# A change to a kernel

A Trainium2 kernel in raw Bass for eight cores. Each change is traced through the code before it is run; then its result is given, and at the end why.

## The inputs

From the reference program:

~~~python
D_MODEL = 1024
BATCH = 4
SEQ = 4096
DEPTH = 1
D_MIX = 2 * D_MODEL
D_POOL = D_MIX // 2
D_MLSTM = D_MIX - D_POOL
POOL_WINDOWS = (2, 4, 8, 16)
N_POOL_GROUPS = len(POOL_WINDOWS)
POOL_GROUP_DIM = D_POOL // N_POOL_GROUPS
N_HEADS = 4
HEAD_DIM = D_MLSTM // N_HEADS
QKV_BLOCK = 4
N_QKV_BLOCKS = D_MLSTM // QKV_BLOCK
CONV_WIDTH = 5
CHUNK = 128
N_DIRS = 2
EPS = 1e-6
NEG_INF = -1e30
def setup_inputs(seed: int = 0) -> dict:
    key = jax.random.key(seed)
    ks = jax.random.split(key, 20)
    nrm = jax.random.normal
    f32 = jnp.float32
    x = nrm(ks[0], (BATCH, SEQ, D_MODEL), f32)
    norm_in_g = 1.0 + 0.1 * nrm(ks[1], (DEPTH, D_MODEL), f32)
    w_in = nrm(ks[2], (DEPTH, D_MODEL, 2 * D_MIX), f32) * D_MODEL ** -0.5
    pool_w = nrm(ks[3], (DEPTH, N_POOL_GROUPS, POOL_GROUP_DIM, POOL_GROUP_DIM), f32) * POOL_GROUP_DIM ** -0.5
    pool_scale = 1.0 + 0.1 * nrm(ks[4], (DEPTH, D_POOL), f32)
    conv_w = nrm(ks[5], (DEPTH, CONV_WIDTH, D_MLSTM), f32) * CONV_WIDTH ** -0.5
    conv_b = 0.01 * nrm(ks[6], (DEPTH, D_MLSTM), f32)
    w_q = nrm(ks[7], (DEPTH, N_QKV_BLOCKS, QKV_BLOCK, QKV_BLOCK), f32) * QKV_BLOCK ** -0.5
    w_k = nrm(ks[8], (DEPTH, N_QKV_BLOCKS, QKV_BLOCK, QKV_BLOCK), f32) * QKV_BLOCK ** -0.5
    w_v = nrm(ks[9], (DEPTH, N_QKV_BLOCKS, QKV_BLOCK, QKV_BLOCK), f32) * QKV_BLOCK ** -0.5
    w_gates = nrm(ks[10], (DEPTH, N_DIRS, 3 * D_MLSTM, 2 * N_HEADS), f32) * (3 * D_MLSTM) ** -0.5
    b_i = 0.1 * nrm(ks[11], (DEPTH, N_DIRS, N_HEADS), f32)
    b_f = jnp.linspace(3.0, 6.0, N_HEADS, dtype=f32) + 0.1 * nrm(ks[12], (DEPTH, N_DIRS, N_HEADS), f32)
    b_gates = jnp.concatenate([b_i, b_f], axis=-1)
    mh_norm_w = 1.0 + 0.1 * nrm(ks[13], (DEPTH, D_MLSTM), f32)
    skip_w = 1.0 + 0.1 * nrm(ks[14], (DEPTH, D_MLSTM), f32)
    w_out = nrm(ks[15], (DEPTH, D_MIX, D_MODEL), f32) * D_MIX ** -0.5
    norm_out_g = 1.0 + 0.1 * nrm(ks[16], (D_MODEL,), f32)
    return {"x": x, "norm_in_g": norm_in_g, "w_in": w_in, "pool_w": pool_w, "pool_scale": pool_scale,
            "conv_w": conv_w, "conv_b": conv_b, "w_q": w_q, "w_k": w_k, "w_v": w_v,
            "w_gates": w_gates, "b_gates": b_gates, "mh_norm_w": mh_norm_w, "skip_w": skip_w,
            "w_out": w_out, "norm_out_g": norm_out_g}
~~~

## The kernel

This version passes the check below. Parts that the changes do not touch are left out, as marked.

~~~python
import numpy as np
import concourse.bass as bass
import concourse.mybir as mybir
from concourse.bass_utils import run_bass_kernel_spmd
F32 = mybir.dt.float32
BF16 = mybir.dt.bfloat16
AF = mybir.ActivationFunctionType
ALU = mybir.AluOpType
D = 1024
SEQ = 4096
NOWN = 2048
EPS = 1e-6
POOL_WINDOWS = (2, 4, 8, 16)
BAND_AT = [0, 130, 262, 398]
BAND_END_AT = [542, 671, 801, 933]
N_BAND = 1072
N_TPE = 9
def merged(*lists):
    placed = []
    for n, elements in enumerate(lists):
        total = sum(w for w, _ in elements) or 1.0
        at = 0.0
        for j, (w, steps) in enumerate(elements):
            placed.append((at / total, n, j, steps))
            at += w
    placed.sort(key=lambda p: p[:3])
    return [s for p in placed for s in p[3]]
def x_list(tiles):
    out = []
    for x in tiles:
        turn = [("xT", x), ("uTd" if x % 2 else "uTa", x)] if x < N_TPE else [("xtr", x)]
        out.append((1.0, ([("xstat", 5)] if x == 5 else []) + [("xn", x)] + ([("xdma", x + 3)] if 5 <= x + 3 < 32 else [])))
        ahead = [("xstat", x + 1)] if x + 1 < 32 and x != 4 else []
        out.append((1.0, turn + ahead + ([("utst", x // 4)] if x % 4 == 3 and x >= 15 else [])))
    return out
def pace(name, i):
    if name == "px":
        return ("mx", 1 + i // 4, 1 + 2 * (i % 4))
    if name == "pz":
        return ("mx", 3 + i // 4, 1 + 2 * (i % 4))
    if name == "mz":
        return ("conv", 7, i)
    return ("U", 0, 28 + i // 4, i % 4)
WO_ROWS = (12, 13, 14, 15, 9, 10, 11, 0, 1, 2, 3)
def paced(steps, names):
    behind = {}
    for name, n in names:
        for i in range(n):
            behind.setdefault(pace(name, i), []).append(("wld", name, i))
    return [s for st in steps for s in [st] + behind.get(st, [])]
def a_list(b):
    out = [(0.0, [("edge", 0)] if b == 0 else [("halo", b)] + ([("edge", 7)] if b == 7 else []))]
    if b == 0:
        for cc in range(8):
            out.append((2.0, [("mx", 0, cc), ("mxh", cc)]))
            if cc >= 1:
                out.append((1.1, [("conv", 0, cc - 1)]))
        out.append((1.1, [("conv", 0, 7)]))
        return out
    for cc in range(8):
        out.append((1.7, [("mx", b, cc)]))
    for cc in range(8):
        out.append((1.1, [("conv", b, cc)]))
    if b >= 4:
        out.append((0.0, [("cst", b)]))
        for cc in range(8):
            out.append((0.25, [("q", b, cc)]))
        out.append((0.0, [("qst", b)]))
    return out
def kv_list(T):
    return [(0.5, ([("ct", T)] if T < 16 else []) + [("vt", T, 0)]), (0.5, [("vt", T, 1), ("va1", T)] + ([("vrst", T)] if T >= 16 else []))]
def scan_list(d, T, kv=()):
    upd = T != (31 if d == 0 else 16)
    out = [(0.6, [("S", 0, T), ("srst", T), ("ctst", T)])] + list(kv) if d == 0 else []
    def u(h):
        return [("U", d, T, h), ("X", d, T, h)] if upd else []
    def cb(h):
        return [("cb", d, T, h)] if upd else []
    def ev(h):
        return [("hf", T, h)] if d == 0 else [("ho", T, h)]
    out.append((0.8, [("B", d, T, 0)]))
    out.append((1.4, [("dn", d, T, 0)] + u(0)))
    out.append((1.4, ev(0) + ev(1) + cb(0) + u(1)))
    out.append((0.8, cb(1) + [("B", d, T, 1)]))
    out.append((1.4, [("dn", d, T, 1)] + u(2)))
    out.append((1.4, ev(2) + ev(3) + cb(2) + u(3)))
    out.append((0.1, cb(3) + ([("hfst", T)] if d == 0 and T < 30 else [])))
    return out
def b_list(b):
    out = [(2.0, ([("ct", T) for T in range(4 * b, 4 * b + 4)] if b >= 4 else []) + [("gate", b), ("gb1", b)]), (3.5, [("gexp", b), ("gln", b)])]
    if b < 4:
        out += [(2.0, [("suf", b)]), (0.8, [("gc", b), ("gz", b)]), (1.0, [("gx", b)])]
        for T in range(4 * b, 4 * b + 4):
            out += kv_list(T)
        out.append((0.8, []))
        for h in range(4):
            out.append((1.0, [("UU", b, h), ("X1", b, h)] + ([("cb", 0, 15, h)] if b == 3 else [])))
        return out
    out += [(0.8, [("gc", b), ("gz", b)]), (1.0, [("gx", b)])]
    out += kv_list(4 * b)
    for T in range(4 * b, 4 * b + 4):
        out += scan_list(0, T, kv_list(T + 1) if T % 4 != 3 else ())
    return out
def px_elements(T):
    return [(1.75, [("px", T, 0)]), (1.75, [("px", T, 1)])]
def bulk_list(p):
    first, second = px_elements(2 * p + 1), px_elements(2 * p) if p >= 8 else []
    if p == 15:
        return first + second + [(1.75, [("mz", p, j)] + ([("wld", "wo2")] if j == 3 else [])) for j in range(4)]
    out = first + [(1.75, [("pz", p + 1, 0)]), (1.75, [("pz", p + 1, 1)])]
    out += [(0.35, [("band", p + 1, 0)]), (1.75, [("pz", p + 1, 2)]), (0.35, [("band", p + 1, 1)]), (1.75, [("pz", p + 1, 3)])]
    if p == 7:
        return out + [(0.35, [("band", 8, 2)]), (0.35, [("band", 8, 3)])]
    out += [(0.0, [("ldu", p - 1)]), (0.35, [("band", p + 1, 2)]), second[0], (0.35, [("band", p + 1, 3)]), second[1]]
    return out + [(1.75, [("mz", p, j)]) for j in range(4)]
LENGTH = {"mx": 1.73, "conv": 1.08, "q": 0.25, "gate": 1.6, "gc": 0.7, "vt": 0.22, "S": 0.45, "B": 0.67, "U": 0.25,
          "px": 1.73, "pz": 1.75, "mz": 1.75, "band": 0.35}
def needs(st):
    if st[0] == "mx":
        b = st[1]
        return [("xtr", min(4 * b + 4, 31))] + ([("vt", 4 * b - 5, 1), ("gate", b - 2)] if b >= 6 else [])
    if st[0] == "conv" and st[1] >= 6:
        return [("S", 0, 4 * st[1] - 5)]
    if st[0] == "q" and st[1] >= 6:
        return [("B", 0, 4 * st[1] - 5, 1)]
    if st[0] == "gate":
        return [("conv", st[1], 7)]
    if st[0] == "ct":
        return [("conv", st[1] // 4, 7)] + ([("U", 0, st[1] - 4, 3)] if st[1] >= 20 else [])
    if st[0] == "S":
        return [("q", st[2] // 4, 7)]
    return []
def scan_blocks(bulk):
    def spread(start, length, elements):
        total, at, out = sum(w for w, _ in elements), 0.0, []
        for w, steps in elements:
            out.append((start + length * at / total, steps))
            at += w
        return out
    scan, gates, fill, tiles = [], [], [], []
    for i in range(4):
        b = 4 + i
        gates += spread(i - 0.25, 0.2, [(1.0, [("ct", 4 * b + n) for n in range(3)] + [("gate", b), ("gb1", b)]), (1.0, [("gexp", b), ("gln", b)]),
                                        (1.0, [("gc", b), ("gz", b)]), (1.0, [("gx", b)])])
        elements = [(0.0, [("ct", 4 * b + 3)])] + kv_list(4 * b)
        for T in range(4 * b, 4 * b + 4):
            elements += scan_list(0, T, kv_list(T + 1) if T % 4 != 3 else ())
        scan += spread(i, 1.0, elements)
        if i < 3:
            fill += spread(i - 0.2, 1.0, a_list(b + 1))
        if i < 2:
            tiles += spread(i - 0.2, 1.0, x_list([x for x in range(4 * b + 9, 4 * b + 13) if x < 32]))
    fill += spread(2.8, 1.2, [(0.0, [("ldu", 14)])] + bulk_list(15)[:4] + bulk[:7])
    del bulk[:7]
    bulk[:0] = bulk_list(15)[4:]
    out, placed, now, pd, bb, state = [], set(("xtr", x) for x in range(25)) | set(("vt", x, 1) for x in range(16)), 0.0, 0.0, 0.0, {}
    placed |= set(("conv", 4, cc) for cc in range(8)) | set(("q", 4, cc) for cc in range(8))
    def ready(st):
        if st[0] == "U":
            return max(pd, state.get(("vt", st[2]), 0.0))
        if st[0] == "B":
            return max(bb, state.get((0, st[2] - 1, 2 * st[3] + 1), 0.0), state.get(("vt", st[2]), 0.0), state.get(("S", st[2]), 0.0))
        if st[0] == "gc":
            return state.get(("gate", st[1]), 0.0)
        if st[0] == "vt":
            return state.get(("gc", st[1] // 4), 0.0)
        return 0.0
    def first(steps):
        return next((st for st in steps if st[0] in LENGTH), None)
    def allowed(steps):
        return all(n in placed for st in steps for n in needs(st))
    while scan or gates or fill or tiles:
        heads = sorted((q[0][0], n) for n, q in enumerate((scan, fill, gates, tiles)) if q and allowed(q[0][1]))
        n = heads[0][1]
        queue = (scan, fill, gates, tiles)[n]
        if n in (0, 2) and first(queue[0][1]) and ready(first(queue[0][1])) > now:
            n = next((m for _, m in heads if m == 1 or m == 0 and n == 2 and not ready(first(scan[0][1]) or ("none",)) > now), n)
        steps = (scan, fill, gates, tiles)[n].pop(0)[1]
        for st in steps:
            if st[0] in LENGTH:
                now = max(now, ready(st)) + LENGTH[st[0]]
            if st[0] == "U":
                pd = now + 1.7
                state[st[1:]] = now + 2.8
            elif st[0] == "B":
                bb = now + 2.4
            elif st[0] == "vt" and st[2] == 1:
                state["vt", st[1]] = now + 2.0
            elif st[0] == "S":
                state["S", st[2]] = now + 1.5
            elif st[0] in ("gate", "gc"):
                state[st] = now + (5.0 if st[0] == "gate" else 2.0)
            placed.add(st)
        out += steps
    return out
def fa_list(T):
    return [(2.5, [("bn", T)]), (2.0, [("rs", T)]), (0.5, [("nm", T)]), (2.5, [("hn", T)]), (0.5, [("sct", T)]),
            (1.5, [("hT", T), ("ymt", T)]), (5.0, [("ym", T)])]
def fb_list(T):
    return [(3.5, [("wo", T, 0), ("oo", T, 0)]), (4.5, [("wo", T, 1), ("oo", T, 1)]), (1.5, [("osq", T)]), (1.0, [("os", T)]),
            (1.0, [("outt", T), ("outst", T)])]
def fold_lists(b):
    if b == 0:
        return [(0.3, [("bdt", i)]) for i in range(32)] + [(0.3, [("fold", cc)]) for cc in range(8)] + [(0.3, [("foldev",)])]
    if b == 1:
        return [(1.5, [("aq", h), ("aqev", h)]) for h in range(2)] + [(0.5, [("ldpw",)])]
    if b == 2:
        return [(1.0, [("pws", g)]) for g in range(4)]
    if b == 3:
        return [(1.0, [("pfold", i)]) for i in range(16)]
    return []
def order():
    steps = [("xdma", x) for x in range(5)] + [("cd", 0), ("xstat", 0), ("cd", 1)]
    for x in range(5):
        steps += [s for _, e in x_list([x]) for s in e] + {0: [("cd", 2)], 1: [("cd", 3)], 2: [("wld", "mx"), ("cd", 4)]}.get(x, [])
    for b in range(5):
        steps += merged(a_list(b), b_list(b - 1) if b > 0 else [], x_list([x for x in range(4 * b + 5, 4 * b + 9) if x < 32]),
                        fold_lists(b))
    bulk = []
    for p in range(14, 6, -1):
        bulk += bulk_list(p)
    steps += scan_blocks(bulk)
    share = sum(w for w, _ in bulk) / 16
    steps = paced(steps, (("px", 8), ("pz", 8), ("mz", 8), ("out", len(WO_ROWS))))
    steps += [("ldx", 30), ("ldx", 29)]
    for T in range(31, 15, -1):
        if T >= 17:
            steps += [("ldc", T - 1), ("ldqv", T - 1)]
        if T == 30:
            steps += [("ldx", 31)]
        if 16 <= T <= 28:
            steps += [("ldx", T)]
        if T == 30:
            steps += [("ldh", 29)]
        if 17 <= T <= 29:
            steps += [("ldh", T - 1)]
        part, w = [], 0.0
        while bulk and (w + bulk[0][0] / 2 <= share * 1.001 or T == 16):
            part.append(bulk.pop(0))
            w += part[-1][0]
        steps += merged(scan_list(1, T) + ([(6.0, [])] if T <= 17 else []), fa_list(T + 1) if T < 31 else [], fb_list(T + 2) if 16 < T < 30 else [], part)
    steps += merged(fa_list(16) + [(3.0, [])], fb_list(18) + fb_list(17)) + [s for _, e in fb_list(16) for s in e]
    return steps
def mm_drain(st):
    kind = st[0]
    return {"xT": ("dve", "uTd") if kind == "xT" and st[1] % 2 else ("act", "uTa"), "mx": ("act", "mx"),
            "conv": ("act", "conv"), "q": ("dve", "q"), "gate": ("dve", "gb1"), "gc": ("act", "gx"), "vt": ("dve", "vt"), "S": ("dve", "SR"), "px": ("act", "px"),
            "pz": ("act", "pz"), "mz": ("act", "mz"), "band": ("dve", "band"), "hT": ("dve", "ymt"), "wo": ("dve", "oo"),
            "aq": ("dve", "aqev"), "pfold": ("act", "pfold")}.get(kind)
class Plan:
    def __init__(self, steps):
        self.steps = steps
        self.nth, self.total = {}, {}
        self.use, self.freed = {}, {"mm": [], "pd": [], "bb": []}
        for st in steps:
            self.total[st[0]] = self.total.get(st[0], 0) + 1
            assert st not in self.nth, st
            self.nth[st] = self.total[st[0]]
            if st[0] == "S":
                self.nth[("SR",) + st[1:]] = self.nth[st]
            kind = st[0]
            if kind == "fold" and st[1] == 0:
                self.take("pd", ("fold",), "dve", ("foldev",))
            elif mm_drain(st):
                engine, drain = mm_drain(st)
                self.take("mm", st, engine, (drain,) + st[1:])
            elif kind == "UU":
                self.take("pd" if st[2] % 2 == 0 else "bb", st, "dve", ("X1",) + st[1:])
            elif kind == "U":
                self.take("pd", st, "dve", ("X",) + st[1:])
            elif kind == "B" and st[1] == 0:
                self.take("bb", st, "act", ("hf", st[2], 2 * st[3] + 1))
            elif kind == "B":
                self.take("bb", st, "dve", ("ho", st[2], 2 * st[3] + 1))
    def take(self, ring, st, engine, drain):
        self.use[st] = len(self.freed[ring])
        self.freed[ring].append((engine, drain))
class Lane:
    def __init__(self, name, eng, sems, plan):
        self.name, self.eng, self.sems, self.plan = name, eng, sems, plan
        self.seen = {}
    def wait_ge(self, sem, n):
        if n > self.seen.get(sem, 0):
            self.eng.wait_ge(self.sems[sem], n)
            self.seen[sem] = n
    def after(self, engine, *step):
        self.wait_ge(engine + "_" + step[0], self.plan.nth[step])
class Sems(dict):
    def __init__(self, nc):
        super().__init__()
        self.nc = nc
    def __missing__(self, name):
        self[name] = self.nc.alloc_semaphore(name="s_" + name)
        return self[name]
class K:
    pass
def bank_free(pe, ring, depth, st):
    u = pe.plan.use[st]
    if u >= depth:
        engine, drain = pe.plan.freed[ring][u - depth]
        pe.after(engine, *drain)
def mm(lane, k, *st):
    return k.MM[lane.plan.use[st] % 4]
def build_program():
    nc = bass.Bass("TRN2", target_bir_lowering=False)
    k = K()
    def din(name, shape, dt=F32):
        return nc.dram_tensor(name, shape, dt, kind="ExternalInput").ap()
    k.xl = din("xl", [SEQ, D])
    k.w_in = din("w_in", [D, 4 * D])
    k.w_pxT = din("w_pxT", [D, D])
    k.w_out = din("w_out", [2 * D, D])
    k.pool_w = din("pool_w", [1024, 256])
    k.w4 = din("w4", [128, 32 * 4])
    k.wg = din("wg", [128, 24 * 16])
    k.small = din("small", [128, 80])
    k.bmask = din("bmask", [128, 128])
    k.bcast = din("bcast", [128, 3 * D])
    k.cst = din("cst", [128, 4 * 128])
    k.ident = din("ident", [128, 128])
    k.bands = din("bands", [128, N_BAND])
    k.out = nc.dram_tensor("out", [NOWN, D], F32, kind="ExternalOutput").ap()
    def dscr(name, shape, dt):
        return nc.dram_tensor(name, shape, dt, kind="Internal").ap()
    k.UT_s = dscr("UT_s", [4, 128, 2, 8, 256], BF16)
    k.UT15_s = dscr("UT15_s", [128, 8, 128], BF16)
    k.C_s = dscr("C_s", [4, 128, 4096], BF16)
    k.Q_s = dscr("Q_s", [4, 128, 4096], BF16)
    k.CT_s = dscr("CT_s", [16, 128, D], BF16)
    k.SR_s = dscr("SR_s", [16, 128, 512], BF16)
    k.VAR_s = dscr("VAR_s", [16, 128, 1028], BF16)
    k.HF_s = dscr("HF_s", [16, 128, D], F32)
    at = [16512]
    def area(size):
        o = at[0]
        at[0] += (size + 31) // 32 * 32
        return o
    def sb(name, shape, dt, offset):
        return nc.alloc_sbuf_tensor_at("sb_" + name, shape, dt, offset=offset)
    def fresh(name, shape, dt):
        n = 1
        for s in shape[1:]:
            n *= s
        return sb(name, shape, dt, area(n * (4 if dt == F32 else 2)))
    o_wmx = area(16384)
    k.WMX = sb("w_mx", [128, 8, D], BF16, o_wmx)
    k.WMZ = sb("w_mz", [128, 8, D], BF16, o_wmx)
    k.WPX = fresh("w_px", [128, 8, D], BF16)
    k.WPZ = fresh("w_pz", [128, 8, D], BF16)
    k.CST = fresh("cst", [128, 3 * 128], F32)
    k.IDB = fresh("idb", [128, 128], BF16)
    k.G_OUT = fresh("g_out", [128, D], F32)
    k.BND = fresh("bnd", [128, N_BAND], BF16)
    k.SM = fresh("sm", [128, 80], F32)
    k.GA = fresh("ga", [128, 16, 8], F32)
    k.GF = fresh("gf", [128, 16, 8], F32)
    k.GD = fresh("gd", [128, 16, 8], F32)
    k.W1 = fresh("w1", [128, 4, 4], F32)
    k.DB = fresh("db", [128, 4], F32)
    k.ZG = fresh("zg", [128, 4, 16], F32)
    k.EX = fresh("ex", [128, 4, 8], F32)
    k.SPL = fresh("spl", [128, 4, 8], F32)
    k.SUF = fresh("suf", [128, 5, 4], F32)
    k.ZW = fresh("zw", [128, 4, 8], F32)
    k.MH = fresh("mh", [128, 4], F32)
    k.SSR = fresh("ssr", [128, 16], F32)
    k.SS = fresh("ss", [128, 8], F32)
    k.DN = fresh("dn", [128, 8], F32)
    k.BS = fresh("bs", [128, 4, 6], F32)
    k.MV = fresh("mv", [128, 4, 2], F32)
    k.RS = fresh("rs", [128, 12], F32)
    k.CS = [fresh(f"cs{h}", [128, 2, 257], F32) for h in range(4)]
    k.ST = [fresh(f"st{i}", [128, 4, 128], BF16) for i in range(2)]
    k.SR = fresh("sr", [128, 4, 128], BF16)
    k.JUNK = fresh("junk", [128, D], BF16)
    o_cb, o_hf = area(4 * 2 * 1056), area(12352)
    k.CB = [[sb(f"cb{i}_{h}", [128, 2, 257], BF16, o_cb + (i * 4 + h) * 1056) for h in range(4)] for i in range(2)]
    k.HF = [sb(f"hf{i}", [128, D], F32, o_hf + i * 4096) for i in range(2)]
    k.VAR = [sb(f"var{i}", [128, 4, 257], BF16, o_hf + 8192 + i * 2080) for i in range(2)]
    k.HF3 = [k.HF[1], k.HF[0], sb("hf3_2", [128, D], F32, o_hf + 8192)]
    k.BDT = sb("bdt", [128, 24, 128], F32, o_cb)
    k.WG = sb("wg", [128, 24, 16], F32, o_cb + 12288)
    k.W4 = sb("w4", [128, 32, 4], F32, o_cb + 13824)
    k.BMASK = sb("bmask", [128, 32, 4], F32, o_cb + 14336)
    k.LS = sb("ls", [128, 128], F32, o_cb + 20288)
    k.PWF = sb("pwf", [128, 8, 256], F32, o_cb)
    k.SCL = sb("scl", [128, D], F32, o_cb + 8192)
    k.PWS = sb("pws", [128, 8, 256], BF16, o_cb + 12288)
    o = area(18944)
    k.G_IN = sb("g_in", [128, D], F32, o)
    k.CD = sb("cd", [128, 40, 128], BF16, o + 4096)
    k.AQ = sb("aq", [128, 8, 128], BF16, o + 14336)
    k.BDV = sb("bdv", [128, 8, 128], BF16, o + 16384)
    k.WF = sb("wf", [128, 16, 16], BF16, o + 18432)
    k.SPZ = [sb(f"spz{i}", [128, 2, 256], BF16, o + i * 1024) for i in range(2)]
    o_gin = o
    k.PX = [sb(f"px{i}", [128, D], BF16, o + 4096 + i * 2048) for i in range(5)]
    k.HN = sb("hn", [128, D], BF16, o + 14336)
    k.CT3 = [sb("ct3_0", [128, D], BF16, o + 16384)]
    o = area(33280)
    k.UT = [sb(f"ut{i}", [128, 8, 528], BF16, o + i * 8448) for i in range(2)]
    k.XT = [sb(f"xt{i}", [128, D], F32, o + 16896 + i * 4096) for i in range(3)]
    k.XN = [sb(f"xn{i}", [128, D], BF16, o + 29184 + i * 2048) for i in range(2)]
    k.WO = sb("w_out", [128, 16, D], BF16, o)
    o = area(16512)
    k.MXT = [sb(f"mxt{i}", [128, 8, 516], BF16, o + i * 8256) for i in range(2)]
    k.UTP = [sb(f"utp{i}", [128, 8, 256], BF16, o + i * 4096) for i in range(2)]
    o_oo2 = o + 8256
    k.TT = sb("tt", [128, 8, 128], F32, o + 12352)
    o = area(16384)
    k.CTB = [sb(f"ctb{i}", [128, 4, 8, 128], BF16, o + i * 8192) for i in range(2)]
    k.SMZ = [sb(f"smz{i}", [128, 8, 256], BF16, o + i * 4096) for i in range(2)]
    k.CT3.append(sb("ct3_1", [128, D], BF16, o_gin + 2048))
    k.C3 = [sb(f"c3_{i}", [128, 8, 128], BF16, o + 8192 + i * 2048) for i in range(3)]
    o = area(16384)
    k.QTB = [sb(f"qtb{i}", [128, 4, 8, 128], BF16, o + i * 8192) for i in range(2)]
    k.Q3 = [sb(f"q3_{i}", [128, 8, 128], BF16, o + 8192 + i * 2048) for i in range(2)]
    k.YM = [sb(f"ym{i}", [128, 8, 128], BF16, o + 12288 + i * 2048) for i in range(2)]
    k.WPXT = sb("w_pxt", [128, 8, D], BF16, o)
    o_yp = o
    o = area(8192)
    k.XT += [sb(f"xt{i}", [128, D], F32, o + (i - 3) * 4096) for i in (3, 4)]
    k.CT = [sb(f"ct{i}", [128, D], BF16, o + i * 2048) for i in range(4)]
    k.OO = [sb(f"oo{i}", [128, D], F32, o + i * 4096) for i in range(2)] + [sb("oo2", [128, D], F32, o_oo2)]
    o = area(8320)
    k.VAF = [sb(f"vaf{i}", [128, 4, 257], BF16, o + i * 2080) for i in range(4)]
    k.VA3 = [sb(f"va3_{i}", [128, 4, 257], BF16, o + 4096 + i * 2080) for i in range(2)]
    k.YPT = [sb(f"ypt{i}", [128, 8, 256], BF16, o_yp + i * 4096) for i in range(2)] + [sb("ypt2", [128, 8, 256], BF16, o)]
    k.MM = [nc.alloc_psum_tensor(f"ps_mm{i}", [128, 512], F32) for i in range(4)]
    k.BB = nc.alloc_psum_tensor("ps_bb", [128, 2, 512], F32)
    k.PD = nc.alloc_psum_tensor("ps_pd", [128, 2, 512], F32)
    k.LF, k.LR, k.ONES = [k.CST[:, i * 128:(i + 1) * 128] for i in range(3)]
    k.CONVB, k.WN, k.SKIP, k.CW, k.GBIAS = k.SM[:, 0:8], k.SM[:, 8:16], k.SM[:, 16:24], k.SM[:, 24:64], k.SM[:, 64:80]
    sems = Sems(nc)
    plan = Plan(order())
    sp_program(Lane("sp", nc.sync, sems, plan), k)
    pool_program(Lane("pool", nc.gpsimd, sems, plan), k)
    act_program(Lane("act", nc.scalar, sems, plan), k)
# ... lines 439 to 443 left out
def nth_of(T, ring):
    return len([t for t in range(16, T + 1) if t % ring == T % ring])
def sp_program(sp, k):
    s, e = sp.sems, sp.eng
    for kind, *a in sp.plan.steps:
# ... lines 449 to 479 left out
        elif kind == "cst":
            b = a[0]
            sp.after("act", "conv", b, 7)
            e.dma_start(out=k.C_s[b - 4, :, :].rearrange("p (t c q) -> p t c q", c=8, q=128),
                        in_=k.CTB[b % 2][:, :, :, :]).then_inc(s[f"cst{b % 2}"], 16)
# ... lines 485 to 489 left out
        elif kind == "ct":
            T = a[0]
            sp.after("act", "conv", T // 4, 7)
            if T < 4:
                sp.after("dve", "xn", 4)
# ... lines 495 to 498 left out
        elif kind == "ctst":
            T = a[0]
            sp.wait_ge(f"ct{T % 4}", 16 * (T // 4 + 1))
            e.dma_start(out=k.CT_s[T - 16, :, :], in_=k.CT[T % 4][:]).then_inc(s[f"ctst{T % 4}"], 16)
        elif kind == "srst":
            T = a[0]
            sp.after("dve", "SR", 0, T)
            e.dma_start(out=k.SR_s[T - 16, :, :].rearrange("p (h t) -> p h t", t=128), in_=k.SR[:, :, :]).then_inc(s["srst"], 16)
        elif kind == "vrst":
            T = a[0]
# ... lines 509 to 512 left out
        elif kind == "hfst":
            T = a[0]
            sp.after("act", "hf", T, 3)
            e.dma_start(out=k.HF_s[T - 16, :, :], in_=k.HF[T % 2][:]).then_inc(s[f"hfst{T % 2}"], 16)
        elif kind == "ldpw":
# ... lines 518 to 520 left out
            e.dma_start(out=k.G_OUT[:], in_=k.bcast[:, D:2 * D]).then_inc(s["c_gout"], 16)
        elif kind == "ldu":
            p = a[0]
            if p >= 13:
                sp.after("pe", "conv", 6, 7)
                sp.after("pe", "gate", 6)
                sp.after("pe", "vt", 27, 1)
                sp.after("pool", "halo", 7)
            if p <= 12:
                sp.after("pe", "pz", p + 2, 3)
                sp.after("pe", "mz", p + 2, 3)
            if p == 7:
                sp.wait_ge("utst1", 16)
                e.dma_start(out=k.UTP[1][:, :, 128:256], in_=k.UT15_s[:, :, :]).then_inc(s["ldu1"], 16)
            else:
                b = p // 2
                sp.wait_ge(f"utst{b % 2}", {4: 32, 5: 48, 6: 64, 7: 80}[b])
                e.dma_start(out=k.UTP[p % 2][:, :, :], in_=k.UT_s[b - 4, :, p % 2, :, :]).then_inc(s[f"ldu{p % 2}"], 16)
        elif kind == "ldc":
            T = a[0]
# ... lines 541 to 549 left out
        elif kind == "ldqv":
            T = a[0]
# ... lines 552 to 569 left out
        elif kind == "ldh":
            T = a[0]
# ... lines 572 to 581 left out
        elif kind == "ldx":
            T = a[0]
# ... lines 584 to 589 left out
            elif T == 29:
                sp.after("pe", "vt", 31, 1)
                sp.after("pe", "gate", 7)
                sp.after("pe", "conv", 7, 7)
            else:
                sp.wait_ge(f"outst{T % 3}", 16 * ldx_nth(T + 3))
            e.dma_start(out=k.OO[T % 3][:], in_=k.xl[T * 128:(T + 1) * 128, :]).then_inc(s[f"ldx{T % 3}"], 16)
        elif kind == "outst":
            T = a[0]
            sp.after("dve", "outt", T)
            e.dma_start(out=k.out[(T - 16) * 128:(T - 15) * 128, :], in_=k.OO[T % 3][:]).then_inc(s[f"outst{T % 3}"], 16)
def ct_free(lane, T):
    if T < 20:
        lane.after("pe", "UU", T // 4 - 1 if T < 16 else 3, 3)
    else:
        lane.after("pe", "U", 0, T - 4, 3)
        lane.wait_ge(f"ctst{T % 4}", 16 * ((T - 4) // 4 - 3))
def c_of(lane, k, T):
    if T == 31:
        lane.after("act", "conv", 7, 7)
        return k.CTB[1][:, 3, :, :]
    lane.wait_ge(f"ldc{T % 3}", 16 * (ldx_nth(T) - (1 if T % 3 == 1 else 0)))
    return k.C3[T % 3]
def qv_of(lane, k, T):
    if T == 31:
        lane.after("dve", "q", 7, 7)
        lane.after("dve", "vt", 31, 1)
        lane.after("pool", "va1", 31)
        lane.after("dve", "SR", 0, 31)
        lane.wait_ge("ct3", 128)
        return k.QTB[1][:, 3, :, :], k.VAR[1], k.CT[3], k.SR
    lane.wait_ge(f"ldqv{T % 2}", 64 * ((31 - T) // 2 + (1 - T % 2)))
    return k.Q3[T % 2], k.VA3[T % 2], k.CT3[T % 2], k.ST[T % 2]
def ldx_nth(T):
    return len([t for t in range(T, 32) if t % 3 == T % 3])
def xt_of(x):
    return x if x in (3, 4) else x % 3
def xt_nth(x):
    return len([t for t in range(x + 1) if xt_of(t) == xt_of(x)])
def wait_turned(lane, x):
    if x < N_TPE:
        lane.after(*(("dve", "uTd", x) if x % 2 else ("act", "uTa", x)))
    else:
        lane.wait_ge(f"tr{x % 2}", 16 * sum(2 if t % 4 == 0 else 1 for t in range(N_TPE + (x - N_TPE) % 2, x + 1, 2)))
def wait_u(lane, x):
    wait_turned(lane, x)
    if x >= 1:
        wait_turned(lane, x - 1)
def pool_program(pool, k):
# ... lines 639 to 646 left out
    for kind, *a in pool.plan.steps:
# ... lines 648 to 663 left out
        elif kind == "edge":
            if a[0] == 0:
                e.memset(k.MXT[0][:, :, 0:2], 0.0).then_inc(s["pool_edge"], 1)
            else:
                pool.after("pe", "conv", 5, 7)
                pool.after("pe", "gate", 5)
                pool.after("pe", "vt", 23, 1)
                e.memset(k.MXT[1][:, :, 514:516], 0.0).then_inc(s["pool_edge"], 1)
        elif kind == "halo":
            b = a[0]
            pool.after("act", "mx", b - 1, 7)
            if b >= 2:
                pool.after("pe", "conv", b - 2, 7)
                pool.after("pe", "gate", b - 2)
                pool.after("pe", "vt", 4 * (b - 2) + 3, 1)
# ... lines 679 to 690 left out
        elif kind == "va1":
            T = a[0]
# ... lines 693 to 704 left out
        elif kind == "wld":
# ... lines 706 to 711 left out
            elif a[0] == "wo2":
                pool.wait_ge("utst1", 80)
                pool.after("pe", "pz", 15, 3)
                pool.after("pe", "mz", 15, 3)
                e.dma_start(out=k.WO[:, 4:9, :], in_=w_out_v[:, 4:9, :], max_dma_last_dim=4096).then_inc(s["c_wo"], 16)
            else:
                name, i = a
                pool.after("pe", *pace(name, i))
                if name == "px":
                    e.dma_start(out=k.WPXT[:, i, :], in_=k.w_pxT[i * 128:(i + 1) * 128, :], max_dma_last_dim=4096).then_inc(s["c_wpxt"], 16)
                elif name == "pz":
                    if i == 0:
                        e.dma_start(out=k.BND[:], in_=k.bands[:, :], max_dma_last_dim=4096).then_inc(s["c_bnd"], 16)
                    e.dma_start(out=k.WPZ[:, i, :], in_=w_in_v[:, i, D:2 * D], max_dma_last_dim=4096).then_inc(s["c_wpz"], 16)
                elif name == "mz":
                    pool.after("pe", "mx", 7, 7)
                    e.dma_start(out=k.WMZ[:, i, :], in_=w_in_v[:, i, 3 * D:4 * D], max_dma_last_dim=4096).then_inc(s["c_wmz"], 16)
# ... lines 729 to 735 left out
        elif kind == "rs":
            T = a[0]
# ... lines 738 to 744 left out
        elif kind == "sct":
            T = a[0]
# ... lines 747 to 751 left out
        elif kind == "ym":
            T = a[0]
# ... lines 754 to 757 left out
            pool.wait_ge("pool_tadd", 32 - T)
            pool.after("act", "mz", p, 3)
            if T <= 29:
                pool.after("pe", "wo", T + 2, 1)
# ... lines 762 to 765 left out
        elif kind == "os":
            T = a[0]
# ... lines 768 to 775 left out
def load_w_mx(pool, k, w_in_v, j):
    pool.eng.dma_start(out=k.WMX[:, :, j * 256:(j + 1) * 256], in_=w_in_v[:, :, 2 * D + j * 256:2 * D + (j + 1) * 256],
                       max_dma_last_dim=4096).then_inc(pool.sems[f"c_wmx{j}"], 16)
def vaf_free(lane, T):
    if 4 <= T < 20:
        lane.after("pe", "UU", T // 4 - 1 if T < 16 else 3, 3)
    elif T >= 20:
        lane.after("pe", "B", 0, T - 4, 1)
        lane.after("pe", "U", 0, T - 4, 3)
def var_free(lane, T):
    if T >= 18:
        lane.wait_ge(f"vrst{T % 2}", 16 * nth_of(T - 2, 2))
    else:
        lane.after("pe", "gc", 3)
        lane.after("pe", "pfold", 15)
def act_program(act, k):
    s, e = act.sems, act.eng
    for kind, *a in act.plan.steps:
# ... lines 794 to 802 left out
        elif kind == "uTa":
# ... lines 804 to 808 left out
            op = e.activation(out=k.UT[b % 2][:, :, i * 128:(i + 1) * 128], in_=src, func=AF.Copy)
            if x >= 4 and i == 0:
                op = e.activation(out=k.UT[(b - 1) % 2][:, :, 512:514], in_=src[:, :, 0:2], func=AF.Copy)
            op.then_inc(s["act_uTa"], 1)
# ... lines 813 to 816 left out
        elif kind == "mx":
            b, cc = a
            act.after("pe", "mx", b, cc)
            if b >= 2:
                act.after("pe", "conv", b - 2, 7)
                act.after("pe", "gate", b - 2)
                act.after("pe", "vt", 4 * (b - 2) + 3, 1)
                act.after("pool", "halo", b - 1)
            n = 510 if b == 7 else 512
            e.activation(out=k.MXT[b % 2][:, cc, 4:4 + n], in_=mm(act, k, kind, *a)[:, 0:n], func=AF.Copy).then_inc(s["act_mx"], 1)
        elif kind == "conv":
            b, cc = a
            act.after("pe", "conv", b, cc)
            act.wait_ge("c_sm", 16)
            if b >= 2:
# ... lines 832 to 846 left out
        elif kind == "gx":
            b = a[0]
            GP = mm(act, k, "gc", b)
# ... lines 850 to 864 left out
        elif kind == "cb":
# ... lines 866 to 871 left out
            act.after("dve", "X", d, T, h)
            if d == 0 and T >= 17:
                act.after("pe", "B", 0, T - 1, h // 2)
            elif d == 0:
# ... lines 876 to 882 left out
        elif kind == "hf":
# ... lines 884 to 889 left out
            e.activation(out=k.HF[T % 2][:, h * 256:(h + 1) * 256], in_=k.BB[:, h % 2, 0:256], func=AF.Copy,
                         scale=k.DN[:, 4 + h:5 + h]).then_inc(s["act_hf"], 1)
        elif kind == "px":
            T, half = a
            act.after("pe", "px", T, half)
            if T >= 27:
                act.after("pe", "conv", 7, 7)
            else:
                act.after("pe", "band", (T + 4) // 2, 3)
            e.activation(out=k.PX[T % 5][:, half * 512:(half + 1) * 512], in_=mm(act, k, kind, *a)[:], func=AF.Copy).then_inc(s["act_px"], 1)
        elif kind == "pz":
            p, j = a
            act.after("pe", "pz", p, j)
            if j >= 2:
                act.after("dve", "band", p, j - 2)
            elif p < 15:
                act.after("dve", "band", p + 1, j + 2)
            e.activation(out=k.SPZ[j % 2][:, :, :], in_=mm(act, k, kind, *a)[:].rearrange("p (c t) -> p c t", t=256),
                         func=AF.Silu).then_inc(s["act_pz"], 1)
        elif kind == "mz":
            p, j = a
            act.after("pe", "mz", p, j)
            if p >= 14:
                act.after("pe", "S", 0, 27)
# ... lines 914 to 924 left out
        elif kind == "hn":
            T = a[0]
# ... lines 927 to 935 left out
        elif kind == "osq":
            T = a[0]
# ... lines 938 to 942 left out
def wait_ut_free(lane, x):
    b = x // 4
    if b == 2:
        lane.after("pe", "mxh", 7)
    elif b > 2:
        lane.after("pe", "mx", b - 2, 7)
    if b >= 5:
        lane.wait_ge(f"utst{b % 2}", {5: 16, 6: 32, 7: 48}[b])
def dve_program(dve, k):
    s, e = dve.sems, dve.eng
    for kind, *a in dve.plan.steps:
# ... lines 954 to 1009 left out
        elif kind == "gz":
            b = a[0]
            GP = mm(dve, k, "gc", b)
# ... lines 1013 to 1050 left out
        elif kind == "S":
            d, T = a
            dve.after("pe", "S", d, T)
            dve.wait_ge("c_cst", 32)
            if d == 0 and T >= 18:
                dve.after("pe", "B", 0, T - 2, 1)
            scores = mm(dve, k, "S", d, T)[:].rearrange("p (h t) -> p h t", t=128)
# ... lines 1058 to 1074 left out
        elif kind == "X":
            d, T, h = a
            dve.after("pe", "U", d, T, h)
            if d == 1 and T == 31:
                dve.after("act", "cb", 0, 30, h)
                op = e.tensor_copy(out=k.CS[h][:, :, :], in_=k.PD[:, :, 0:257])
            else:
                before = T - 1 if d == 0 else T + 1
                dve.after("act", "cb", d, before, h)
                if d == 0 and T == 16:
                    dve.after("dve", "X1", 3, h)
                    scale = 1.0
# ... lines 1087 to 1092 left out
        elif kind == "ho":
            T, h = a
            HF = k.HF3[(31 - T) % 3]
# ... lines 1096 to 1102 left out
        elif kind == "bn":
            T = a[0]
            HF = k.HF3[(31 - T) % 3]
# ... lines 1106 to 1115 left out
        elif kind == "nm":
            T = a[0]
# ... lines 1118 to 1120 left out
        elif kind == "ymt":
            T = a[0]
# ... lines 1123 to 1125 left out
            else:
                dve.after("pe", "vt", 31, 1)
                dve.after("pe", "gate", 7)
                dve.after("pe", "conv", 7, 7)
            e.tensor_tensor(out=k.TT[:, :, :], in0=mm(dve, k, "hT", T).bitcast(BF16).rearrange("p (c q) -> p c q", q=128),
                            in1=k.WN.unsqueeze(2).broadcast_to([128, 8, 128]), op=ALU.mult).then_inc(s["dve_ymt"], 1)
        elif kind == "band":
            p, j = a
            dve.after("pe", "band", p, j)
            dve.after("act", "pz", p, j)
            if p >= 14:
# ... lines 1137 to 1150 left out
        elif kind == "outt":
            T = a[0]
# ... lines 1153 to 1158 left out
def ypt_of(p):
    return (15 - p) % 3
def u_of(lane, k, p):
    if p == 15:
        wait_u(lane, 31)
        return k.UT[1][:, :, 256:512]
    lane.wait_ge(f"ldu{p % 2}", 16 * ((15 - p) // 2 + (1 if p % 2 == 0 else 0)))
    return k.UTP[p % 2]
def pe_program(pe, k):
    s, e = pe.sems, pe.eng
    for st in pe.plan.steps:
        kind, a = st[0], st[1:]
        if st in pe.plan.use and kind not in ("UU", "U", "B"):
            bank_free(pe, "mm", 4, st)
        if kind == "xT":
# ... lines 1174 to 1189 left out
        elif kind == "mx":
# ... lines 1191 to 1198 left out
            op.then_inc(s["pe_mx"], 1)
        elif kind == "conv":
            b, cc = a
            pe.after("act", "mx", b, cc)
# ... lines 1203 to 1214 left out
        elif kind == "q":
            b, cc = a
            pe.after("act", "conv", b, cc)
            pe.after("dve", "aqev", 1)
            e.matmul(mm(pe, k, *st)[:].rearrange("p (t q) -> p t q", q=128), lhsT=k.AQ[:, cc, :], rhs=k.CTB[b % 2][:, :, cc, :],
                     start=True, stop=True).then_inc(s["pe_q"], 1)
        elif kind == "gate":
            b = a[0]
            pe.after("act", "conv", b, 7)
            pe.after("dve", "foldev")
            ps = mm(pe, k, *st)
# ... lines 1226 to 1274 left out
        elif kind == "S":
            d, T = a
            b, i = T // 4, T % 4
            pe.after("act", "conv", b, 7)
            pe.after("dve", "q", b, 7)
            c, q = k.CTB[b % 2][:, i, :, :], k.QTB[b % 2][:, i, :, :]
# ... lines 1281 to 1285 left out
        elif kind == "B":
            d, T, j = a
            b, i = T // 4, T % 4
            bank_free(pe, "bb", 1, st)
            inter = not (d == 1 and T == 31)
            before = T - 1 if d == 0 else T + 1
            if inter:
# ... lines 1293 to 1336 left out
        elif kind == "pfold":
# ... lines 1338 to 1346 left out
            op.then_inc(s["pe_pfold"], 1)
        elif kind == "px":
            T, half = a
            u = u_of(pe, k, T // 2)
# ... lines 1351 to 1355 left out
            op.then_inc(s["pe_px"], 1)
        elif kind in ("pz", "mz"):
            p, j = a
            u = u_of(pe, k, p)
# ... lines 1360 to 1367 left out
            op.then_inc(s["pe_" + kind], 1)
        elif kind == "band":
            p, j = a
            pe.wait_ge("c_bnd", 16)
            pe.after("act", "px", 2 * p - 1, 1)
            ps = mm(pe, k, *st)
            hw = POOL_WINDOWS[j] // 2
            at, end = BAND_AT[j], BAND_END_AT[j]
            for c2 in range(2):
                cc = 2 * j + c2
                o = c2 * 256
                def part(t, lo, hi, col):
                    return e.matmul(ps[:, o + lo:o + hi], lhsT=k.PX[t % 5][:, cc * 128:(cc + 1) * 128], rhs=k.BND[:, col:col + hi - lo],
                                    start=(c2 == 0 and t == 2 * p), stop=(c2 == 1 and t == 2 * p - 1), skip_group_check=True)
                part(2 * p, 0, 128 + hw, at + hw)
                if p == 15:
                    part(31, 128 - hw, 256, end)
                else:
                    part(2 * p + 1, 128 - hw, 256, at)
                    part(2 * p + 2, 256 - hw, 256, at)
                op = part(2 * p - 1, 0, hw, at + 128 + hw)
            op.then_inc(s["pe_band"], 1)
        elif kind == "hT":
            T = a[0]
# ... lines 1392 to 1396 left out
        elif kind == "wo":
            T, half = a
            p, t = T // 2, (T % 2) * 128
            pe.wait_ge("c_wo", 16 * (len(WO_ROWS) + 1))
            pe.after("dve", "band", p, 3)
            ps = mm(pe, k, *st)
            for kk in range(16):
# ... lines 1404 to 1427 left out
def _pvec(v):
    return np.ascontiguousarray(np.asarray(v, np.float32).reshape(-1, 128).T)
_CACHE = {}
def _prep_inputs(x, norm_in_g, w_in, pool_w, pool_scale, conv_w, conv_b, w_q, w_k, w_v, w_gates, b_gates,
# ... lines 1432 to 1445 left out
    bcast = np.concatenate([np.tile(v[None, :], (128, 1)) for v in (f(norm_in_g)[0], f(norm_out_g), f(pool_scale)[0])], 1)
    maps = []
    for core in range(8):
# ... lines 1449 to 1457 left out
        small = np.concatenate([_pvec(f(conv_b)[0]), _pvec(f(mh_norm_w)[0]), _pvec(f(skip_w)[0]), _pvec(cw.reshape(-1)),
                                np.tile(bias16[None, :], (128, 1))], 1)
# ... lines 1460 to 1481 left out
~~~

## The check

Each version is built for the chip and then run in the instruction-level simulator with its race detector on. The run must end, and the outputs must be finite and agree with the reference within bounds. A version can fail by a data race, a semaphore race, a deadlock, NaN or inf, wrong values, a read of memory that it has not written, or a refusal by the build. The simulator fills memory that was never written with NaN and refuses most reads of bytes that still belong to an earlier tile.

## Change 1, to the kernel above

~~~diff
--- before.py
+++ after.py
@@ -127,10 +127,16 @@
         return [("conv", st[1], 7)]
     if st[0] == "ct":
         return [("conv", st[1] // 4, 7)] + ([("U", 0, st[1] - 4, 3)] if st[1] >= 20 else [])
+    if st[0] == "px":
+        return [("conv", 7, 7)]
+    if st[0] == "mz":
+        return [("S", 0, 27)]
+    if st[0] == "band":
+        return [("B", 0, 27, 1)]
     if st[0] == "S":
         return [("q", st[2] // 4, 7)]
     return []
-def scan_blocks(bulk):
+def scan_blocks():
     def spread(start, length, elements):
         total, at, out = sum(w for w, _ in elements), 0.0, []
         for w, steps in elements:
@@ -150,9 +156,7 @@
             fill += spread(i - 0.2, 1.0, a_list(b + 1))
         if i < 2:
             tiles += spread(i - 0.2, 1.0, x_list([x for x in range(4 * b + 9, 4 * b + 13) if x < 32]))
-    fill += spread(2.8, 1.2, [(0.0, [("ldu", 14)])] + bulk_list(15)[:4] + bulk[:7])
-    del bulk[:7]
-    bulk[:0] = bulk_list(15)[4:]
+    fill += spread(2.8, 1.2, [(0.0, [("ldu", 14)])] + bulk_list(15)[:4] + bulk_list(14)[:7] + bulk_list(15)[4:] + bulk_list(14)[7:])
     out, placed, now, pd, bb, state = [], set(("xtr", x) for x in range(25)) | set(("vt", x, 1) for x in range(16)), 0.0, 0.0, 0.0, {}
     placed |= set(("conv", 4, cc) for cc in range(8)) | set(("q", 4, cc) for cc in range(8))
     def ready(st):
@@ -217,9 +221,9 @@
         steps += merged(a_list(b), b_list(b - 1) if b > 0 else [], x_list([x for x in range(4 * b + 5, 4 * b + 9) if x < 32]),
                         fold_lists(b))
     bulk = []
-    for p in range(14, 6, -1):
+    for p in range(13, 6, -1):
         bulk += bulk_list(p)
-    steps += scan_blocks(bulk)
+    steps += scan_blocks()
     share = sum(w for w, _ in bulk) / 16
     steps = paced(steps, (("px", 8), ("pz", 8), ("mz", 8), ("out", len(WO_ROWS))))
     steps += [("ldx", 30), ("ldx", 29)]
~~~

### Trace

1. The diff in its order:
 - `needs` gains `px` (after conv 7,7), `mz` (after S 0,27) and `band` (after B 0,27,1). Host-side placement only.
 - `scan_blocks` loses its parameter.
 - `fill` now holds all of bulk 15 and 14. Newly in the forward scan: mz 15 j=0..3 with `("wld","wo2")`, pz 15,3, ldu 13, band 15,2..3, px 28, mz 14. Memory: SMZ, YPT[0], SPZ, PX[3], UTP[1], WO rows 4 to 8, the four MM banks.
 - `order` starts `bulk` at 13 and calls `scan_blocks()`.

2. Are steps duplicated or lost? Before, the sequence was 15[:4], 14[:7], 15[4:], 14[7:], 13... It is the same now; only the cut between forward and backward scan moves. `assert st not in self.nth` holds. No head is blocked for ever: `px` follows a_list(7) in the same queue, and `mz` and `band` wait on scan steps that sit in another queue.

3. SMZ: `k.SMZ` 0 and 1 lie on CTB[0], which holds block 6 (T 24..27). `if p >= 14: act.after("pe", "S", 0, 27)` covers the S reads. The ct DMAs of 24..27 read the block too. PE mz 15,0 stands after band 15,1, hence after B 0,27,1, hence after U 0,27,0 in PE order, where the CT data is consumed. The store cst 6 is waited for, if anywhere, in left-out lines 914 to 924. That wait would belong to the step and move with it.

4. YPT[0] lies on QTB[0], block 6. Bands 15,0 and 15,1 were already in the forward scan, and 15,2 and 15,3 write the same tile later. Band 14 stays in bulk 13. PX: tiles 31,30,29,28 go to slots 1,0,4,3, all distinct, and `if T >= 27` waits for conv 7,7, which frees CD. UTP[1] (ldu 13) lies in MXT[0]; `p >= 13` waits for conv 6,7, gate 6, vt 27,1 and halo 7. These three places are ordered.

5. MM ring: only `gc` has a drain (`gx`) in a later element, so four MM uses in between, with act as drainer, would lock up. By hand for b=7, with t at U 0,26,3: gate ends at t+1.6, so gc is ready at 6.6. S 27 runs to 2.05, px 29,1 to 3.78, B 27,0 and U 27,0 to 4.70; pz 15,0 to 6.45; U1 to 6.70; gc to 7.40; B1 to 8.07; then gx at place 2.90. No MM use falls between. Earlier gates see the same fill as before.

6. Does `wo2` lock the pool queue? It waits for `pool.after("pe", "pz", 15, 3)`, a step that follows mz 15,3. A lock needs a va1(T) behind wo2 on pool and B 0,T before pz 15,3 on PE. For T = 29..31 kv(T) is placed a whole tile before B 0,T, and each U1 right after U0 is unready for 1.7, which pulls the next fill step. So pz 15,3 comes first and the cycle does not form.

7. What does `wo2` overwrite? WO starts at the UT area, 2048 bytes a row, so rows 4:9 are bytes 8192 to 18432. UT[0] ends at 8448, UT[1] at 16896, and XT[0] follows. Hence row 4 covers UT[0] bytes 8192 to 8447: plane 7 begins at 7*1056 = 7392, so these are its columns 400 to 527. Up to column 511 they hold u of block 6.

8. Who reads those bytes last? The mx matmuls, ordered by the PE waits, and the store utst 6, a DMA into UT_s[2] that takes columns 0 to 511 (two halves of 256). Its completion is `utst0` at 64: `{4: 32, 5: 48, 6: 64, 7: 80}`. The wo2 block waits for `utst1` 80, pz 15,3 and mz 15,3. Block 6 stores on utst0, which it does not name.

9. Is utst0 64 reached another way? `wait_ut_free` for b=7 takes utst1 48, and for b=6 utst0 32, which is block 4. ldu 14 waits for utst1. ldu 13 does wait for utst0 64, but on sp, after pz 15,3 in the order, and wo2 does not wait for sp. PE waits for ldu 13 only from p=13. The Trainium skill's DMA page says issue order does not make transfers complete in order; only the full semaphore count shows that one has finished.

10. So in the old order a wait for `utst0` 64 ahead of `wo2` would be one of pool's own earlier waits. The natural holders are the `out` loads of rows 0 to 3 (i = 7..10), which lie wholly in UT[0] and must wait for that store. They are paced at U 0,29,3 and U 0,30,0..2. In the old order wo2 stood in the T=31 part of the backward scan, after all of them.

11. Where does wo2 stand now? Continuing step 5 from 8.07: pz 1 to 9.82, U2 10.07, band 0 and pz 2 to 12.17, U3 of 27 at 12.42, kv 28, S 28 and kv 29 to 13.75. Tile 28: B0 waits for kv 28 at 14.86, so band 1 and mz 0 go to 15.85; B0 16.52, U0 16.77, mz 1 to 18.52, U1 18.77, mz 2 to 20.52, B1 21.19, U2 21.44. U3 is unready until 23.14, so mz 15,3 with wo2 goes next, then U 0,28,3.

12. So wo2 precedes `("wld","out",7)`, row 0, and rows 1 to 3, on the pool queue. If the utst0 wait belongs to those rows, the write of row 4 has no wait on utst0 itself ahead of it on pool. Lines 729 to 735, which hold the out waits, are left out. Rows 12..15 and 9..11, issued ahead of rows 0 to 3, lie at 18432 and above, in XT and XN, and have no need of utst0.

13. Remaining places: `WO` rows 5 to 8 fall on UT[1], covered by utst1 80 and by pz and mz 15; the XT[0] part was turned before PE could read u of block 7. mz weights are loaded behind conv 7,i, earlier in the order than any mz step.

14. Weighing: no deadlock, bank or placement fault is found. The one access left in doubt is row 4 of the wo2 load over the tail of UT[0] against the store utst 6, whose utst0 wait would come with loads that now stand behind it. Stale values are unlikely, since the store is old by then; a race detector might still see the two accesses as unordered. The forecast is a data race, with the doubt lying in the left-out out waits.

Verdict before the run: it fails with a data race (chance of passing: 29 in 100).

### Result

The version deadlocked.

~~~text
DeadlockException: Deadlock detected!
simulate(): machine quiescent with 5 timeline(s) still parked — deadlock:
  Core 0: ACT waits for PL, PL waits for DVE, DVE waits for PE, PE waits for ACT.
  Core 0: ACT is stuck at I-2399 (EventSemaphore, just before kernel.py:923): s_pool_ym (Sem164) is 1 and must be >= 2. PL I-1236 (TensorTensor, kernel.py:769) would add 1, but comes 3 instructions after I-1233, where PL is stuck; 14 more instructions would add to it.
  Core 0: PL is stuck at I-1233 (EventSemaphore, just before kernel.py:761): s_dve_ymt (Sem200) is 1 and must be >= 2. DVE I-4014 (TensorTensor, kernel.py:1134) would add 1, but comes 10 instructions after I-4004, where DVE is stuck; 14 more instructions would add to it.
  Core 0: DVE is stuck at I-4004 (EventSemaphore, just before kernel.py:1094): s_pe_U (Sem144) is 69 and must be >= 70. PE I-8509 (Matmult, kernel.py:1322) would add 1, but comes 19 instructions after I-8490, where PE is stuck; 50 more instructions would add to it.
  Core 0: PE is stuck at I-8490 (EventSemaphore, just before kernel.py:1370): s_act_mz (Sem202) is 8 and must be >= 9. ACT I-2400 (Activation, kernel.py:923) would add 1, but comes 1 instruction after I-2399, where ACT is stuck; 23 more instructions would add to it.
  Core 0: SP is stuck at I-589 (EventSemaphore, just before kernel.py:604): s_dve_outt (Sem169) is 0 and must be >= 1. DVE I-4036 (TensorScalarPtr, kernel.py:1161) would add 1, but comes 32 instructions after I-4004, where DVE is stuck; 15 more instructions would add to it.
~~~

## Trying a fix

`s_act_mz` at 8 means that mz 15 and 14 are drained; the ninth is mz 13,0. Its drain on ACT likely waits for `pool_ym` 2, since `SMZ[1]` still serves tiles 31 and 30. ym 30 needs ymt 30, behind X 1,29,1 on DVE, hence U 1,29,1. `fa_list(30)` belongs to T=29. With `range(13, 6, -1)` the share is 146.3/16 = 9.14, and mz 13,0 starts at weight 15.4, in T=30. After it come mz 13,1, wo 31,0, mz 13,2, and mz 13,3 needs its bank, ahead of U 1,29,1: a cycle. Before the change 19.95 of weight stood in front and mz 13 fell in T=28. The repair must keep that distance; empty elements of those weights do it for every later p. Separately, `wo2` now precedes the row 0 load and lacks block 6's store wait.

~~~diff
--- before.py
+++ after.py
@@ -221,5 +221,5 @@
         steps += merged(a_list(b), b_list(b - 1) if b > 0 else [], x_list([x for x in range(4 * b + 5, 4 * b + 9) if x < 32]),
                         fold_lists(b))
-    bulk = []
+    bulk = [(w, []) for w, _ in bulk_list(15)[4:] + bulk_list(14)[7:]]
     for p in range(13, 6, -1):
         bulk += bulk_list(p)
@@ -715,4 +715,5 @@
                 load_w_mx(pool, k, w_in_v, 3)
             elif a[0] == "wo2":
+                pool.wait_ge("utst0", 64)
                 pool.wait_ge("utst1", 80)
                 pool.after("pe", "pz", 15, 3)
~~~

The empty elements restore the total 166.25 and share 10.39, so bulk 13 to 7 return to the tiles T they had in the passing kernel, and mz 13 again follows ym 30. Bulk 15 and 14 stay in the forward scan, which the failing run completed. The wait for `utst0` 64 names an old store and closes the possible race on row 4. The remaining risk is an unordered access through left-out lines that the deadlock hid. Chance of passing: 82 in 100.

The patched version passed the check.

The run confirms that the empty elements cure the deadlock (the patched version was not run on a chip). Later pairs return to their old tiles too. Given up is bulk work beside all of T=31 and nearly all of T=30; lists 15 and 14 stay in the forward scan. The `utst0` wait was never run alone: it rests on left-out `out` waits and may be more order than needed. The `pool_ym` wait, marked likely in the try, is shown by the message: ACT stands before the activation that would raise `s_act_mz` to 9 and needs `s_pool_ym` at 2. That this wait guards the reuse of `SMZ[1]` is inferred, since its line is left out.

## Why change 1 failed

The rule comes from the code and the message: a chain of waits and in-order queues must not lead back to the step where it began. `SMZ` has two tiles, so the drain of `mz p` waits for the `ym` steps of pair p+2. A place ahead of them is safe only while nothing that those `ym` steps need stands behind that drain. Here `mz 13,3` needed the MM bank of `mz 13,0` on PE, ahead of U 1,29,1, which ym 30 needs. No wait kept it behind U 1,29,1; only the 19.95 of leftover work from lists 15 and 14 had. The semaphore cycle would hang a chip too (not run).

The trace in hindsight. The forecast of a failure held, but its kind, a data race, was wrong. Step 2's sentence "It is the same now; only the cut between forward and backward scan moves" is true of the sequence; the fault was to take the moved cut as harmless. No step ran the `while bulk and (w + bulk[0][0] / 2 <= share * 1.001 ...)` loop for T=31, 30 and 29.

Step 3 looked at `SMZ` only for the block 6 data beneath it and not for its reuse two pairs later, though `SMZ` has two tiles and `ym` waits for `act mz p,3`. Step 5's test of the MM ring covered only the forward scan, as did step 6's test of the pool queue, and step 14's "no deadlock" rested on these two.

Steps 7 to 12 built a race on WO row 4. The first run reported only the deadlock although Pool was already past `wo2`, which speaks against it; the patched version carries an added `utst0` wait, so its pass neither confirms nor refutes it. Step 10's "natural holders" was a guess.

To carry over. When a cut between two schedules moves, rerun the loop that deals out the remainder and compare each reused buffer's refill with the place of the step that frees it. Where the refill comes first, follow the in-order queues and the banks to see whether the freeing step can still be reached.
